# A change to a kernel

A Trainium2 kernel in Tile. Each change is traced through the code before it is run; then its result is given, and at the end why.

## The inputs

From the reference program:

~~~python
D_MODEL = 2048
BATCH = 1
SEQ = 1024
DEPTH = 1
F32 = jnp.float32
HEAD_DIM = 64
GROUP_WIDTH = D_MODEL // 4
D_MIX = 4 * GROUP_WIDTH
CONV_WIDTH = 3
RWKV_HEADS = GROUP_WIDTH // HEAD_DIM
RWKV_DECAY_RANK = 96
RWKV_A_RANK = 96
RWKV_GATE_RANK = 128
RWKV_GN_EPS = 64e-5
ATT_HEADS = GROUP_WIDTH // HEAD_DIM
ATT_KV_HEADS = max(1, ATT_HEADS // 4)
WINDOW = 128
ATT_BLOCK = 128
N_BUCKETS = 32
NEG_INF = -1e30
S5_CH = 16
S5_GROUPS = GROUP_WIDTH // S5_CH
S5_STATE = 64
N_EXPERT_GROUPS = 4
EXPERTS_PER_GROUP = 8
N_EXPERTS = N_EXPERT_GROUPS * EXPERTS_PER_GROUP
TOP_K = 2
D_EXPERT = D_MODEL // 4
MOE_BLOCK = 128
ALPHA = (2 * DEPTH) ** 0.25
BETA = (8 * DEPTH) ** -0.25
LN_EPS = 1e-5
RW_OFF = 3 * GROUP_WIDTH
RW_COLS = 3 * GROUP_WIDTH + RWKV_DECAY_RANK + RWKV_A_RANK + RWKV_GATE_RANK
ATT_OFF = RW_OFF + RW_COLS
ATT_Q = ATT_HEADS * HEAD_DIM
ATT_KV = ATT_KV_HEADS * HEAD_DIM
S5_OFF = ATT_OFF + ATT_Q + 2 * ATT_KV
N_IN = S5_OFF + GROUP_WIDTH
~~~

The reference program's inputs, by name, type and shape:

~~~text
x: float32 [1, 1024, 2048]
c: float32 [1, 2048]
w_ada: float32 [1, 2048, 12288]
b_ada: float32 [1, 12288]
ln_g: float32 [1, 2, 2048]
ln_b: float32 [1, 2, 2048]
w_in: float32 [1, 2048, 4672]
w_out: float32 [1, 2048, 2048]
conv_w: float32 [1, 3, 512]
rwkv_mu: float32 [1, 1856]
rwkv_w0: float32 [1, 512]
rwkv_w2: float32 [1, 96, 512]
rwkv_a0: float32 [1, 512]
rwkv_a2: float32 [1, 96, 512]
rwkv_g2: float32 [1, 128, 512]
rwkv_kk: float32 [1, 512]
rwkv_ka: float32 [1, 512]
rwkv_rk: float32 [1, 8, 64]
rwkv_gn_g: float32 [1, 512]
rwkv_gn_b: float32 [1, 512]
attn_sinks: float32 [1, 8]
rel_bias: float32 [32, 8]
s5_lambda_re: float32 [1, 32, 64]
s5_lambda_im: float32 [1, 32, 64]
s5_log_dt: float32 [1, 32]
s5_b_re: float32 [1, 32, 64, 16]
s5_b_im: float32 [1, 32, 64, 16]
s5_c_re: float32 [1, 32, 16, 64]
s5_c_im: float32 [1, 32, 16, 64]
s5_d: float32 [1, 32, 16]
s5_glu_w: float32 [1, 512, 512]
s5_glu_b: float32 [1, 512]
router_group_w: float32 [1, 2048, 4]
router_group_b: float32 [1, 4]
router_expert_w: float32 [1, 2048, 32]
router_expert_b: float32 [1, 32]
moe_w1: float32 [1, 32, 2048, 512]
moe_w3: float32 [1, 32, 2048, 512]
moe_w2: float32 [1, 32, 512, 2048]
~~~

## The kernel

This version passes the check below. Parts that the changes do not touch are left out, as marked.

~~~python
import math
import numpy as np
import concourse.bass as bass
import concourse.tile as tile
from concourse import mybir
from concourse.bass import ds
F32 = mybir.dt.float32
F32R = mybir.dt.float32r
I32 = mybir.dt.int32
AF = mybir.ActivationFunctionType
ALU = mybir.AluOpType
AX = mybir.AxisListType
PSUM = bass.MemoryType.PSUM
DRAM = bass.MemoryType.DRAM
D = 2048
S = 1024
HT = 512
KT = D // 128
ALPHA = 2.0 ** 0.25
LN_EPS = 1e-5
CDEC = math.exp(-0.5)
NCH = HT // 64
NEG = -1e30
NE, NOV = 32, 15
NB = NE + NOV
BIG = 1 << 16
TWO_PI = 2 * math.pi
MAGIC = 12582912.0
def _top(v, bits):
    i = np.float32(v).view(np.uint32) & np.uint32((0xFFFFFFFF << (24 - bits)) & 0xFFFFFFFF)
    return float(np.uint32(i).view(np.float32))
# ... lines 32 to 39 left out
    def rkv(i):
        return [("rkv"[j] + str(i), RW + 512 * j + 128 * i, 128) for j in range(3)]
    def conv(i):
        return [("bch"[j] + str(i), 512 * j + 128 * i, 128) for j in range(3)]
# ... lines 44 to 53 left out
GROUPS = _groups()
def _perm():
    idx = []
    for g in GROUPS:
        for _, c0, w in g:
            for c in (c0 if isinstance(c0, tuple) else (c0,)):
                idx.append((c, w // 2 if isinstance(c0, tuple) else w))
    return idx
VEC = {}
def _vec_rows():
    rows = []
    def add(name, src, parts):
        VEC[name] = len(rows)
        for a, n in parts:
            rows.append((src, a, n))
# ... lines 69 to 76 left out
VROWS = _vec_rows()
NV = len(VROWS)
# ... lines 79 to 111 left out
def _pack(d):
    at, cols, n = {}, [], 0
    for k, v in d.items():
        v = np.asarray(v, np.float32).reshape(128, -1)
        at[k] = (n, v.shape[1])
        cols.append(v)
        n += v.shape[1]
    return at, np.ascontiguousarray(np.concatenate(cols, 1))
_PER, _MIX, OH = _consts()
PER_AT, PER = _pack(_PER)
MIX_AT, MIX = _pack(_MIX)
class K:
    def __init__(s, tc, io):
        s.tc, s.nc, s.io = tc, tc.nc, io
        s.psb = {}
        s.psum = None
    def ps(s, tag, shape=(128, 512)):
        return s.psum.tile(list(shape), F32, name=tag, tag=tag, bufs=s.psb[tag])
    def t2(s, n=512, dt=F32):
        return s.M.tile([128, n], dt, name="t2", tag="t2", bufs=s.n2)
    def t4(s, n=1024):
        return s.M.tile([128, n], F32, name="t4", tag="t4", bufs=s.n4)
    def t8(s, n=2048):
        return s.M.tile([128, n], F32, name="t8", tag="t8", bufs=s.n8)
    def land(s):
        return s.LP.tile([128, 576], F32, name="land", tag="land", bufs=s.nland)
    def vc(s, name, i=0):
        j = VEC[name] + i
        return s.vecs[:, j:j + 1]
    def ln_stats(s, pool, x, tag):
        nc = s.nc
        st = pool.tile([128, 4, 6], F32, name="st" + tag, tag="st" + tag, bufs=2)
        for i in range(4):
            nc.vector.bn_stats(st[:, i], x[:, 512 * i:512 * i + 512])
        mv = pool.tile([128, 2], F32, name="mv" + tag, tag="mv" + tag, bufs=4)
        nc.vector.bn_aggr(mv, st)
        nc.vector.tensor_scalar(mv[:, 1:2], mv[:, 1:2], LN_EPS, None, op0=ALU.add)
        nc.scalar.activation(mv[:, 1:2], mv[:, 1:2], AF.Sqrt)
        nc.vector.reciprocal(mv[:, 1:2], mv[:, 1:2])
        return mv
    def norm(s, pool, out, x, tag):
        mv = s.ln_stats(pool, x, tag)
        s.nc.vector.tensor_scalar(out, x, mv[:, 0:1], mv[:, 1:2], op0=ALU.subtract, op1=ALU.mult)
    def run(s, out):
        tc, nc, io = s.tc, s.nc, s.io
        dr = s.dram = s.pool("dram", space=DRAM)
        s.hB_d = dr.tile([KT, 128, HT], F32, name="hB_d")
        s.yT_d = dr.tile([KT, 128, S], F32, name="yT_d")
        s.u_d = dr.tile([S, 512], F32, name="u_d")
        s.mod_d = dr.tile([4, D], F32, name="mod_d")
        s.F_d = dr.tile([8, 384], F32, name="F_d")
        s.F2_d = dr.tile([128, 8, 384], F32, name="F2_d")
        s.s5_tab = dr.tile([8, 128, 7, 4, 128], F32, name="s5_tab")
        s.r_d = dr.tile([S, D], F32, name="r_d")
        s.x1_d = dr.tile([S, D], F32, name="x1_d")
        s.h2_d = dr.tile([S, D], F32, name="h2_d")
        s.list_d = dr.tile([128 * NB, 4], F32, name="list_d")
        s.y_d = dr.tile([2 * S, D], F32, name="y_d")
        cp = s.cp = s.pool("const")
        s.per = cp.tile([128, PER.shape[1]], F32, name="per")
        nc.sync.dma_start(s.per, io["per"])
        s.vecs = cp.tile([128, NV], F32, name="vecs")
        nc.sync.dma_start(s.vecs, io["vecs"])
        s.c = {k: s.per[:, a:a + n] for k, (a, n) in PER_AT.items()}
        s.L = cp.tile([128, 8, 36], F32, name="logits")
        wp = s.W = tc.tile_pool(name="W", bufs=1)
# ... lines 178 to 182 left out
    def pool(s, name, **kw):
        return s.stack.enter_context(s.tc.tile_pool(name=name, bufs=1, **kw))
    def wload(s, src, width, k2):
        nc = s.nc
        with s.tc.high_priority(offset=s.prio):
            raw = s.W.tile([128, 2, 512], F32, name="wraw", tag="wraw", bufs=3)
            nc.sync.dma_start(raw[:, :, 0:width], src[256 * k2:256 * k2 + 256].rearrange("(k p) n -> p k n", p=128))
            hi = s.W.tile([128, 2, 512], F32R, name="whi", tag="whi", bufs=2)
            lo = s.W.tile([128, 2, 512], F32R, name="wlo", tag="wlo", bufs=2)
            nc.scalar.copy(hi[:, :, 0:width], raw[:, :, 0:width])
            nc.vector.tensor_sub(lo[:, :, 0:width], raw[:, :, 0:width], hi[:, :, 0:width].bitcast(F32))
        return hi, lo
    prio = 400
    def xsplit(s, src):
        nc = s.nc
        hh = s.W.tile([128, HT], F32R, name="hh", tag="hh", bufs=KT)
        hl = s.W.tile([128, HT], F32R, name="hl", tag="hl", bufs=KT)
        nc.scalar.copy(hh, src)
        nc.vector.tensor_sub(hl, src, hh.bitcast(F32))
        return hh, hl
    def mm3(s, out, a, b, start, stop):
        mm = s.nc.tensor.matmul
        mm(out, a[0], b[0], start=start, stop=False)
        mm(out, a[0], b[1], start=False, stop=False)
        mm(out, a[1], b[0], start=False, stop=stop)
# ... lines 208 to 212 left out
        src = s.io["w_in"][:, c0:c0 + width]
# ... lines 214 to 241 left out
    def token_tile(s, P, i):
        nc = s.nc
        x = P.tile([128, D], F32, name="x", tag="x", bufs=2)
        nc.sync.dma_start(x, s.io["x"][128 * i:128 * i + 128])
        s.norm(P, x, x, "x")
        return x
    def startup(s, P):
        nc, io, c = s.nc, s.io, s.c
        cs = s.cp.tile([128, KT], F32, name="cs")
        s.cs = cs
        nc.scalar.activation(cs, s.vecs[:, VEC["c"]:VEC["c"] + KT], AF.Silu)
        s.scp = s.cp.tile([128, KT], F32, name="scp")
        s.shc = s.cp.tile([128, KT], F32, name="shc")
        xs = [P.tile([128, HT], F32, name="xn", tag="xn", bufs=KT) for _ in range(KT)]
# ... lines 256 to 258 left out
                pt = s.ps("tp")
                for y in range(4):
                    nc.tensor.transpose(pt[:, 128 * y:128 * y + 128], x[:, 128 * (4 * q + y):128 * (4 * q + y) + 128], c["ident"])
# ... lines 262 to 268 left out
        for k2 in range(KT // 2):
            accm = []
            for j in range(2):
                a = P.tile([128, 256], F32, name="acm", tag="acm", bufs=2)
                for q in range(2):
                    w = P.tile([128, 8, 256], F32, name="wa", tag="wa", bufs=5)
# ... lines 275 to 282 left out
            pm = s.ps("tp")
# ... lines 284 to 290 left out
            for kk in range(2):
                k = 2 * k2 + kk
                raw = s.W.tile([128, 1024], F32, name="wraw", tag="wraw", bufs=3)
                nc.sync.dma_start(raw[:, 0:wd], io["w_in"][128 * k:128 * k + 128, 0:wd])
                hi = s.W.tile([128, 1024], F32R, name="whi", tag="whi", bufs=2)
                lo = s.W.tile([128, 1024], F32R, name="wlo", tag="wlo", bufs=2)
# ... lines 297 to 318 left out
                nc.tensor.transpose(pt[:, 128 * y:128 * y + 128], x[:, 128 * k:128 * k + 128], c["ident"])
# ... lines 320 to 323 left out
    def load_half(s, src, col0):
        r = []
        for k2 in range(KT // 2):
            raw = s.W.tile([128, 2, 512], F32, name="wraw", tag="wraw", bufs=3)
            s.nc.sync.dma_start(raw, src[2 * k2:2 * k2 + 2, :, col0:col0 + HT].rearrange("k p t -> p k t"))
            for kk in range(2):
                r.append(s.xsplit(raw[:, kk]))
        return r
    def mod_row(s, ci):
# ... lines 333 to 349 left out
        one = 0.0 if ci // 4 == 1 else 1.0
        nc.vector.scalar_tensor_tensor(b[0:1, 0:512], pm[0:1], one, b[0:1, 0:512], op0=ALU.add, op1=ALU.add)
        nc.sync.dma_start(s.mod_d[ci // 4:ci // 4 + 1, 512 * (ci % 4):512 * (ci % 4) + 512], b[0:1, 0:512])
    def emit(s, tile_, half, ap):
        s.nc.sync.dma_start(s.yT_d[tile_, :, HT * half:HT * half + HT], ap)
    def shift(s, t, idx, n, out, half):
        nc = s.nc
        nc.vector.tensor_copy(t[:n, 63:64], s.carry[:n, idx:idx + 1])
        if half == 0:
            nc.vector.tensor_copy(s.carry[:n, idx:idx + 1], t[:n, 575:576])
        d = s.t2()
        nc.vector.tensor_sub(d[:n, 0:HT], t[:n, 63:575], t[:n, 64:576])
        nc.vector.scalar_tensor_tensor(out, d[:n, 0:HT], s.vc("mu", idx)[:n], t[:n, 64:576], op0=ALU.mult, op1=ALU.add)
    def rw_lora(s, half, res):
        nc = s.nc
        s.lo = [s.LO.tile([128, HT], F32, name=f"lo{i}", tag=f"lo{i}", bufs=1) for i in range(3)]
        for i, (nm, n) in enumerate((("lw", 96), ("la", 96), ("lg", 128))):
            s.shift(res[nm], 12 + i, n, s.lo[i][:n], half)
        nc.scalar.activation(s.lo[0][:96], s.lo[0][:96], AF.Tanh)
        nc.scalar.activation(s.lo[2], s.lo[2], AF.Sigmoid)
    def rwkv(s, half, hp, res):
        nc, c, V, E = s.nc, s.c, s.nc.vector, s.nc.gpsimd
        T = lambda: s.t2()[:, 0:HT]
# ... lines 373 to 385 left out
        V.tensor_tensor_scan(cum, s.reset, sig, 0.0, op0=ALU.mult, op1=ALU.add)
# ... lines 387 to 393 left out
        DC = s.LO.tile([128, NCH], F32, name="DC", tag="DC", bufs=2)
# ... lines 395 to 407 left out
        AR = ARf.rearrange("p (a c t) -> p a c t", a=2, t=64)
        BK = BKf.rearrange("p (c a t) -> p c a t", a=2, t=64)
# ... lines 410 to 414 left out
        V.scalar_tensor_tensor(k0, a, 1.0, k0, op0=ALU.add, op1=ALU.mult)
# ... lines 416 to 421 left out
        NA = s.t4().rearrange("p (e x t) -> p e x t", e=2, t=64)
        RB = s.t8().rearrange("p (e x t) -> p e x t", e=2, t=128)
        WV = s.t4().rearrange("p (e x t) -> p e x t", e=2, t=64)
        G = s.t4().rearrange("p (q h t) -> p q h t", h=2, t=128)
# ... lines 426 to 438 left out
        nt_d = s.dram.tile([2 * NCH, 2, 32, 32], F32, name="nt_d", tag="nt_d", bufs=2)
# ... lines 440 to 442 left out
        NT = s.t4().rearrange("p (i t) -> p i t", t=32)
# ... lines 444 to 448 left out
                nc.tensor.transpose(pt[:, x * 128:(x + 1) * 128], BK[:, 4 * g + 2 * (x % 2) + x // 2].rearrange("p a t -> p (a t)"), c["ident"])
# ... lines 450 to 453 left out
                nc.tensor.transpose(pt[:, x * 128:(x + 1) * 128], vp[:, 64 * ch:64 * ch + 128], c["ident"])
            nc.scalar.copy(WV[64:128, :, 4 * g:4 * g + 4], pt[64:128].rearrange("p (e x t) -> p e x t", e=2, t=64))
        pt = s.ps("rwB")
        for q in range(NCH // 2):
            nc.tensor.transpose(pt[:, q * 128:(q + 1) * 128], AR[:, 0, 2 * q:2 * q + 2].rearrange("p c t -> p (c t)"), c["ident"])
# ... lines 459 to 466 left out
        X = s.t2(256).rearrange("p (j t) -> p j t", t=32)
        E.tensor_copy(X.rearrange("p j t -> p (j t)"), c["xinit"])
        E.memset(NT.rearrange("p i t -> p (i t)")[:, 0:1024:33], 1.0)
        for t in range(1, 32):
            tv = s.LO.tile([128, 8, 32], F32, name="tv", tag="tv", bufs=1)[:, :, 0:t + 1]
            V.tensor_tensor(tv, X[:, :, 0:t + 1], NT[:, 0:t + 1, t][:, None, :].to_broadcast([128, 8, t + 1]), op=ALU.mult)
            V.tensor_reduce(X[:, :, t], tv, axis=AX.X, op=ALU.add)
        XN = s.t2(256).rearrange("p (t j) -> p t j", t=32)
        E.tensor_copy(XN, X.rearrange("p j t -> p t j"))
        xt_d = s.dram.tile([2 * NCH, 2, 4, 8, 32], F32, name="xt_d", tag="xt_d", bufs=2)
        xn_d = s.dram.tile([4, 2 * NCH, 2, 32, 8], F32, name="xn_d", tag="xn_d", bufs=2)
# ... lines 478 to 480 left out
        XT = s.t2().rearrange("p (x t) -> p x t", t=64)
# ... lines 482 to 495 left out
        Q = s.t2(256).rearrange("p (x j) -> p x j", j=32)
# ... lines 497 to 506 left out
        XA = s.t4().rearrange("p (e x t) -> p e x t", e=2, t=64)
# ... lines 508 to 516 left out
        PT = s.t2().rearrange("p (c t) -> p c t", t=64)
        R = AR[:, 1]
# ... lines 519 to 528 left out
        py = s.ps("rwA")
# ... lines 530 to 561 left out
        nc, V = s.nc, s.nc.vector
# ... lines 563 to 586 left out
    def at_kv(s, half, res):
        nc = s.nc
        if half:
            nc.vector.tensor_copy(s.kT[:, 0:128], s.kT[:, HT:HT + 128])
            nc.vector.tensor_copy(s.vt[:, 0], s.vt[:, 4])
        nc.vector.tensor_copy(s.kT[:, 128:], res["ak"][:, 64:576])
        pv = s.ps("rwB")
        for b in range(4):
            nc.tensor.transpose(pv[:, b * 128:b * 128 + 128], res["av"][:, 64 + b * 128:64 + b * 128 + 128], s.c["ident"])
        nc.scalar.copy(s.vt[:, 1:5], pv.rearrange("p (b d) -> p b d", b=4))
    def attention(s, half, res):
        nc, c, V = s.nc, s.c, s.nc.vector
        q = [res["q" + str(i)] for i in range(4)]
        bias = s.t8().rearrange("p (h j) -> p h j", h=8)
        nc.sync.dma_start(bias, bass.AP(tensor=s.F2_d.tensor, offset=s.F2_d.offset + 127, ap=[[8 * 384 - 1, 128], [384, 8], [1, 256]]))
        yo = [s.t2()[:, 0:HT] for _ in range(4)]
        for b in range(4):
# ... lines 604 to 618 left out
            sm = s.LO.tile([128, 8, 5], F32, name="sm", tag="sm", bufs=2)
# ... lines 620 to 633 left out
            for kv in range(2):
                for kb in kbs:
                    pt = s.ps("rwB")
                    for h in range(4):
                        nc.tensor.transpose(pt[:, h * 128:h * 128 + 128], Sc[:, 4 * kv + h, kb * 128:kb * 128 + 128], c["ident"])
                    PT = s.t2()[:, 0:512]
# ... lines 640 to 646 left out
        for i in range(4):
            s.emit(8 + i, half, yo[i])
    def s5_exp(s, x, n, P):
        V = s.nc.vector
        s.s5n += 1
        k, r, y = [P.tile([128, n], F32, name=f"e{s.s5n}_{i}") for i in range(3)]
        ki = P.tile([128, n], I32, name=f"e{s.s5n}i")
# ... lines 654 to 662 left out
        V.tensor_scalar(y, y, 1.0, None, op0=ALU.add)
        V.tensor_scalar(ki, k, 127.0, 8388608.0, op0=ALU.add, op1=ALU.mult)
        V.tensor_mul(y, y, ki.bitcast(F32))
        return y
    def s5_params(s, P, keep):
        nc, c, io, V = s.nc, s.c, s.io, s.nc.vector
        s.s5n = 0
        def t(*sh):
            s.s5n += 1
            return P.tile([128, *sh], F32, name=f"p{s.s5n}")
        def kp(*sh):
            s.s5n += 1
            return keep.tile([128, *sh], F32, name=f"kp{s.s5n}")
# ... lines 676 to 740 left out
        V.tensor_scalar(zi, zi, sg, None, op0=ALU.mult)
    def s5_tables(s, gb):
        nc, c, io, V = s.nc, s.c, s.io, s.nc.vector
        E = nc.gpsimd
        gs = slice(4 * gb, 4 * gb + 4)
        T = [s.t2()[:, 0:512].rearrange("p (g q) -> p g q", g=4) for _ in range(7)]
        F = s.t4()[:, 0:960].rearrange("p (g m c) -> p g m c", g=4, c=16)
        W = s.t2()[:, 0:512].rearrange("p (g m c) -> p g m c", g=4, c=16)
        X = s.t2()[:, 0:512].rearrange("p (g m c) -> p g m c", g=4, c=16)
        par = s.t4()[:, 0:512].rearrange("p (a g c) -> p a g c", a=8, c=16)
        b1, b2, c1, c2, bS, bW, cm, w1 = [par[:, i] for i in range(8)]
        for i, nm in enumerate(("s5_b1", "s5_b2", "s5_c1", "s5_c2")):
            nc.sync.dma_start(par[:, i], io[nm][:, gs])
        bc = lambda x: x[:, gs][:, :, None].to_broadcast([128, 4, 16])
        V.tensor_mul(bS, b1, bc(s.zr))
        V.tensor_mul(w1, b2, bc(s.zi))
        V.tensor_add(bS, bS, w1)
        V.tensor_mul(bW, b2, bc(s.zr))
        V.tensor_mul(w1, b1, bc(s.zi))
        V.tensor_sub(bW, bW, w1)
        V.tensor_scalar(cm, c1, c["sgn"], -1.0, op0=ALU.mult, op1=ALU.mult)
        E.memset(F[:, :, 8:], 0.0)
        def prod(out, p1, q1, p2, q2, op):
            for g in range(4):
                pb = lambda p: p[:, :, 4 * gb + g][:, :, None].to_broadcast([128, 8, 16])
                qb = lambda q: q[:, g][:, None, :].to_broadcast([128, 8, 16])
                E.tensor_tensor(out[:, g], pb(p1), qb(q1), op=ALU.mult)
                E.tensor_tensor(X[:, g], pb(p2), qb(q2), op=ALU.mult)
            E.tensor_tensor(out, out, X, op=op)
        prod(F[:, :, 0:8], s.prv, bS, s.piv, bW, ALU.add)
        prod(W, s.prv, bW, s.piv, bS, ALU.subtract)
        for src, k in ((F, 0), (W, 1)):
            pt = s.ps("rwB")
            for x in range(4):
                nc.tensor.transpose(pt[:, x * 128:x * 128 + 128], src[:, x, 0:8].rearrange("p m c -> p (m c)"), c["ident"])
            nc.scalar.copy(T[k], pt.rearrange("p (x q) -> p x q", x=4))
        pt = s.ps("rwB")
        for x in range(4):
            for tau in range(8):
                nc.tensor.matmul(pt[:, x * 128 + tau * 16:x * 128 + tau * 16 + 16], F[:, x, 7 - tau:15 - tau].rearrange("p m c -> p (m c)"),
                                 cm[:, x], start=True, stop=True)
        nc.scalar.copy(T[4], pt.rearrange("p (x q) -> p x q", x=4))
        H = T[2].rearrange("p g (m c) -> p g m c", c=16)
        Hs = T[3].rearrange("p g (m c) -> p g m c", c=16)
# ... lines 785 to 804 left out
    def s5_run(s):
        nc, c, io, V, E = s.nc, s.c, s.io, s.nc.vector, s.nc.gpsimd
        yT = []
        uv = s.u_d.rearrange("(j t) c -> j t c", t=8)
        v4 = lambda p: p.rearrange("p (x q) -> p x q", x=4)
        H2 = lambda: v4(s.t2()[:, 0:512])
        for ct in range(4):
            Y = s.t4().rearrange("p (t c) -> p t c", c=128)
            for gh in range(2):
                gq = 2 * ct + gh
                T = [H2() for _ in range(7)]
                for k in range(7):
                    nc.sync.dma_start(T[k], s.s5_tab[gq, :, k])
                U = s.t2()[:, 0:512].rearrange("p (t c) -> p t c", c=64)
                nc.sync.dma_start(U, uv[:, :, 64 * gq:64 * gq + 64])
                db = s.LO.tile([128, 64], F32, name="db", tag="db", bufs=2)
# ... lines 821 to 827 left out
                for x in range(4):
                    nc.tensor.transpose(pu[:, x * 128:x * 128 + 128], Uc[:, x], c["ident"])
                Ut = H2()
                nc.scalar.copy(Ut, v4(pu))
                p1, p2 = s.ps("rwB"), s.ps("rwB")
                for x in range(4):
# ... lines 834 to 839 left out
                Z = H2()
# ... lines 841 to 846 left out
                V.tensor_mul(Y2[:, :, 1:], Z, T[6])
                py = s.ps("rwA")
                for x in range(4):
                    o = py[:, x * 128:x * 128 + 128]
                    nc.tensor.matmul(o, Ut[:, x], T[4][:, x], start=True, stop=False)
                    nc.tensor.matmul(o, Y1[:, x, 0:128], T[2][:, x], start=False, stop=False)
                    nc.tensor.matmul(o, Y2[:, x, 0:128], T[3][:, x], start=False, stop=True)
                pyv = py.rearrange("p (x t c) -> p x t c", x=4, c=16)
                Yv = Y[:, :, 64 * gh:64 * gh + 64].rearrange("p t (g c) -> p g t c", c=16)
                for x in range(4):
                    V.tensor_add(Yv[:, x], Yv[:, x], pyv[:, x])
            nc.scalar.activation(Y, Y, AF.Gelu_apprx_tanh)
            yt = s.t4().rearrange("p (j t) -> p j t", t=8)
            yT.append(yt)
            for tq in range(2):
                pt = s.ps("rwB")
                for x in range(4):
                    nc.tensor.transpose(pt[:, x * 128:x * 128 + 128], Y[:, 4 * tq + x], c["ident"])
                nc.scalar.copy(yt[:, :, 4 * tq:4 * tq + 4].rearrange("p j x -> p x j"), pt.rearrange("p (x j) -> p x j", x=4))
        yf = [y.rearrange("p j t -> p (j t)") for y in yT]
        for n in range(4):
            gl = s.t2()[:, 0:512].rearrange("p (k n) -> p k n", k=4)
            nc.sync.dma_start(gl, io["s5_glu_w"][:, 128 * n:128 * n + 128].rearrange("(k p) n -> p k n", p=128))
            for half in range(2):
                hs = slice(HT * half, HT * half + HT)
                pg = s.ps("rwA")
                for k in range(4):
# ... lines 874 to 878 left out
    def startup_and_mix(s):
        tc, nc, io = s.tc, s.nc, s.io
        s.gcol = [0]
        for g in GROUPS:
            s.gcol.append(s.gcol[-1] + sum(w for _, _, w in g))
        s.h = {}
        s.nland = 6
        with tc.tile_pool(name="LP", bufs=1, side=s.R) as s.LP:
            with tc.tile_pool(name="start", bufs=1, side=s.R) as P, tc.tile_pool(name="ps0", bufs=1, space=PSUM) as s.psum:
                s.psb = {"acc": 6, "tp": 2}
                res = s.startup(P)
            s.n2, s.n4, s.n8 = 12, 6, 2
            with tc.tile_pool(name="LO", bufs=1, side=s.R) as s.LO:
                mix = s.LO.tile([128, MIX.shape[1]], F32, name="mix")
# ... lines 893 to 895 left out
                with tc.tile_pool(name="s5p", bufs=1, side=s.R) as P5:
                    s.s5_params(P5, s.LO)
                with tc.tile_pool(name="M", bufs=1, side=s.R) as s.M, tc.tile_pool(name="ps1", bufs=1, space=PSUM) as s.psum:
                    s.psb = {"acc": 4, "rwA": 1, "rwB": 2, "rwS": 1}
                    s.mixers(res)
    def mixers(s, res):
        nc, io = s.nc, s.io
        s.reset = s.LO.tile([128, HT], mybir.dt.bfloat16, name="reset")
        nc.gpsimd.memset(s.reset, 1.0)
        nc.gpsimd.memset(s.reset[:, 0:HT:64], 0.0)
        s.lw = []
        for nm, n in (("rwkv_w2", 96), ("rwkv_a2", 96), ("rwkv_g2", 128)):
            t = s.LO.tile([128, 512], F32, name=nm)
            nc.sync.dma_start(t[:n], io[nm])
            s.lw.append(t)
        s.carry = s.LO.tile([128, 15], F32, name="carry")
        nc.gpsimd.memset(s.carry, 0.0)
        s.zc = s.LO.tile([128, 8], F32, name="zc")
        nc.gpsimd.memset(s.zc, 0.0)
        s.St = [s.LO.tile([128, 64], F32, name=f"St{i}") for i in range(4)]
        for t in s.St:
            nc.gpsimd.memset(t, 0.0)
        s.kT = s.LO.tile([128, 128 + HT], F32, name="kT")
        s.vt = s.LO.tile([128, 5, 128], F32, name="vt")
        s.sinks = s.LO.tile([128, 8], F32, name="sinks")
# ... lines 921 to 923 left out
        for i in range(4, 8):
            todo.append(lambda i=i: s.norm_b(i))
        for gb in range(8):
            todo.append(lambda gb=gb: s.s5_tables(gb))
            todo.append(lambda gb=gb: s.mod_row(2 * gb))
            todo.append(lambda gb=gb: s.mod_row(2 * gb + 1))
        nleft = sum(1 for _ in GROUPS) - 2 + len(GROUPS)
        for half in range(2):
# ... lines 932 to 934 left out
            for gi in range(len(GROUPS)):
                if not (half == 0 and gi < 2):
                    res.update(s.group(gi, half))
                nm = GROUPS[gi][0][0]
# ... lines 939 to 948 left out
                elif nm == "s5" and half == 1:
                    s.s5_run()
                res = {k: v for k, v in res.items() if k not in [x[0] for x in GROUPS[gi]]}
                if gi >= 1:
                    n = 3 if half == 0 else len(todo)
                    for _ in range(min(n, len(todo))):
                        todo.pop(0)()
    def out_and_route(s):
        tc, nc, io, c, V = s.tc, s.nc, s.io, s.c, s.nc.vector
        with tc.tile_pool(name="O", bufs=1, side=s.R) as O, tc.tile_pool(name="ps2", bufs=1, space=PSUM) as s.psum:
            s.psb = {"acc": 5, "tp": 2, "lg": 1}
            def row(src, nm):
                t = O.tile([128, D], F32, name=nm)
                nc.sync.dma_start(t, src.to_broadcast([128, D]))
                return t
            g1 = row(s.mod_d[0:1], "g1")
            sh2 = row(s.mod_d[1:2], "sh2")
            sc2 = row(s.mod_d[2:3], "sc2")
            lg = row(io["ln_g"][0:1], "lg1")
            lb = row(io["ln_b"][0:1], "lb1")
            wr = O.tile([128, KT, 36], F32, name="wr")
            nc.sync.dma_start(wr[:, :, 0:4], io["router_group_w"].rearrange("(k p) n -> p k n", p=128))
            nc.sync.dma_start(wr[:, :, 4:36], io["router_expert_w"].rearrange("(k p) n -> p k n", p=128))
            br = O.tile([128, 36], F32, name="br")
            nc.sync.dma_start(br[:, 0:4], io["router_group_b"].to_broadcast([128, 4]))
            nc.sync.dma_start(br[:, 4:36], io["router_expert_b"].to_broadcast([128, 32]))
            pre = O.tile([128, NB, 4], F32, name="pre")
            nc.gpsimd.memset(pre.bitcast(I32), BIG)
            nc.sync.dma_start(s.list_d.rearrange("(p b) c -> p b c", b=NB), pre)
            for half in range(2):
                y = s.load_half(s.yT_d, HT * half)
                for n in range(4):
                    acc = [s.ps("acc") for _ in range(4)]
                    ns = slice(512 * n, 512 * n + 512)
                    xs = []
                    for j in range(4):
                        x = O.tile([128, 512], F32, name="xp", tag="xp", bufs=4)
                        r0 = HT * half + 128 * j
                        nc.sync.dma_start(x, io["x"][r0:r0 + 128, ns])
                        xs.append(x)
                    for k2 in range(KT // 2):
                        hi, lo = s.wload(io["w_out"][:, ns], 512, k2)
                        for kk in range(2):
                            k = 2 * k2 + kk
                            hh, hl = y[k]
                            for j in range(4):
                                sl = slice(128 * j, 128 * j + 128)
                                s.mm3(acc[j], (hh[:, sl], hl[:, sl]), (hi[:, kk], lo[:, kk]), k == 0, k == KT - 1)
                    for j in range(4):
                        t = O.tile([128, 512], F32, name="rp", tag="rp", bufs=3)
                        V.tensor_mul(t, acc[j], g1[:, ns])
                        V.scalar_tensor_tensor(t, xs[j], ALPHA, t, op0=ALU.mult, op1=ALU.add)
                        r0 = HT * half + 128 * j
                        nc.sync.dma_start(s.r_d[r0:r0 + 128, ns], t)
                for j in range(4):
                    i = 4 * half + j
                    rows = slice(128 * i, 128 * i + 128)
                    r = O.tile([128, D], F32, name="r", tag="r", bufs=2)
                    nc.sync.dma_start(r, s.r_d[rows])
# ... lines 1008 to 1011 left out
                    h = O.tile([128, D], F32, name="h2", tag="h2", bufs=2)
# ... lines 1013 to 1017 left out
                    for q in range(4):
                        pt = s.ps("tp")
                        for x in range(4):
                            nc.tensor.transpose(pt[:, x * 128:x * 128 + 128], h[:, 128 * (4 * q + x):128 * (4 * q + x) + 128], c["ident"])
                        hT = O.tile([128, 512], F32, name="hT", tag="hT", bufs=2)
                        nc.scalar.copy(hT, pt)
                        for x in range(4):
                            k = 4 * q + x
# ... lines 1026 to 1028 left out
    def route(s, P):
        nc, c, V, L = s.nc, s.c, s.nc.vector, s.L
        n = [0]
        def t(*shape, dt=F32):
            n[0] += 1
            return P.tile([128, *shape], dt, name=f"ro{n[0]}")
        def first(eq, m, w):
            sc = t(8, m)
            V.tensor_tensor(sc, eq, c["desc"][:, None, 0:m].to_broadcast([128, 8, m]), op=ALU.mult)
            mx = t(8)
            V.tensor_reduce(mx, sc, axis=AX.X, op=ALU.max)
            V.tensor_tensor(w, sc, mx[:, :, None].to_broadcast([128, 8, m]), op=ALU.is_equal)
        def top(v, m, w):
            mx = t(8)
            V.tensor_reduce(mx, v, axis=AX.X, op=ALU.max)
            eq = t(8, m)
            V.tensor_tensor(eq, v, mx[:, :, None].to_broadcast([128, 8, m]), op=ALU.is_equal)
            first(eq, m, w)
            return mx
# ... lines 1048 to 1053 left out
        gv = t(8)
        V.tensor_reduce(gv, ge, axis=AX.X, op=ALU.add)
        V.reciprocal(gv, gv)
        ev, tmp = t(8, 8), t(8, 8)
        for g in range(4):
            o = og[:, :, g:g + 1].to_broadcast([128, 8, 8])
            V.tensor_mul(ev if g == 0 else tmp, L[:, :, 4 + 8 * g:12 + 8 * g], o)
            if g:
                V.tensor_add(ev, ev, tmp)
        oe = [t(8, 8), t(8, 8)]
        m1 = top(ev, 8, oe[0])
        e2 = t(8, 8)
        V.scalar_tensor_tensor(e2, oe[0], -3.0e38, ev, op0=ALU.mult, op1=ALU.add)
        m2 = top(e2, 8, oe[1])
        w = t(8, 2)
# ... lines 1069 to 1072 left out
        V.tensor_scalar(q, d, 1.0, None, op0=ALU.add)
# ... lines 1074 to 1080 left out
        M = t(8, 32)
# ... lines 1082 to 1084 left out
        for i in range(8):
            V.tensor_add(Mc[:, i + 1], Mc[:, i], M[:, i])
        f = lambda a: a.rearrange("p a b -> p (a b)")
        pp = s.ps("tp")
        nc.tensor.matmul(pp[:, 0:256], c["tri"], f(M), start=True, stop=False)
        nc.tensor.matmul(pp[:, 0:256], c["ones"], f(Mc[:, 0:8]), start=False, stop=True)
        pc = s.ps("tp")
        nc.tensor.matmul(pc[:, 0:32], c["ones"], Mc[:, 8], start=True, stop=True)
        pos = t(8, 32)
# ... lines 1094 to 1098 left out
        nb = t(32)
        V.tensor_reduce(nb, gt, axis=AX.X, op=ALU.add)
        one = t(32)
        V.memset(one, 1.0)
        ci = t(32)
        V.tensor_tensor_scan(ci, one, nb, 0.0, op0=ALU.mult, op1=ALU.add)
        cx = t(32)
        V.tensor_sub(cx, ci, nb)
        le = t(NOV, 32)
        V.tensor_tensor(le, ci[:, None, :].to_broadcast([128, NOV, 32]), c["iota"][:, 0:NOV, None].to_broadcast([128, NOV, 32]), op=ALU.is_le)
        es = t(NOV + 1)
        V.tensor_reduce(es[:, 0:NOV], le, axis=AX.X, op=ALU.add)
        V.tensor_copy(es[:, NOV:], ci[:, 31:32])
        V.tensor_scalar(es[:, 0:NOV], es[:, 0:NOV], 31.0, None, op0=ALU.min)
        s.es = s.cp.tile([128, NOV + 1], I32, name="es")
        V.tensor_copy(s.es, es)
        stores = []
        for j in range(2):
            a = t(8, 32)
            pj, ei, cv = t(8), t(8), t(8)
            for src, dst in ((pos, pj), (c["iota"][:, None, 0:32].to_broadcast([128, 8, 32]), ei), (cx[:, None, :].to_broadcast([128, 8, 32]), cv)):
                V.tensor_mul(a, Oh[j], src)
                V.tensor_reduce(dst, a, axis=AX.X, op=ALU.add)
            ov = t(8)
            V.tensor_scalar(ov, pj, 128.0, None, op0=ALU.is_ge)
            bq = t(8, 7)
            V.tensor_tensor(bq, pj[:, :, None].to_broadcast([128, 8, 7]), c["thr1"][:, None, :].to_broadcast([128, 8, 7]), op=ALU.is_gt)
            pb = t(8)
            V.tensor_reduce(pb, bq, axis=AX.X, op=ALU.add)
            rw = t(8)
            V.scalar_tensor_tensor(rw, pb, -128.0, pj, op0=ALU.mult, op1=ALU.add)
            t1 = t(8)
            V.tensor_add(t1, cv, pb)
# ... lines 1132 to 1134 left out
            V.tensor_add(t1, t1, ei)
            sl = t(8)
            V.scalar_tensor_tensor(sl, rw, float(NB), t1, op0=ALU.mult, op1=ALU.add)
            si = t(8, dt=I32)
            V.tensor_copy(si, sl)
            pay = t(8, 4)
            pi = pay.bitcast(I32)
            V.memset(pay, 0.0)
            V.tensor_copy(pi[:, :, 0], c["tok"])
            V.tensor_scalar(pi[:, :, 1], c["tok"], 2.0, float(j), op0=ALU.mult, op1=ALU.add)
            V.tensor_copy(pay[:, :, 2], w[:, :, j])
            for i in range(8):
                st = nc.gpsimd.indirect_dma_start(out=s.list_d, out_offset=bass.IndirectOffsetOnAxis(ap=si[:, i:i + 1], axis=0),
                                                  in_=pay[:, i], in_offset=None)
                for o in stores:
                    s.tc.declare_no_dep(st.ins, o.ins, reason="each slot is one assignment's")
                stores.append(st)
        s.lst = s.cp.tile([128, NB, 4], F32, name="lst")
        nc.sync.dma_start(s.lst.rearrange("p b c -> p (b c)"), s.list_d.rearrange("(p b) c -> p (b c)", b=NB))
    def gather(s, xg, idx):
        s.nc.gpsimd.indirect_dma_start(out=xg, out_offset=None, in_=s.h2_d, in_offset=bass.IndirectOffsetOnAxis(ap=idx, axis=0),
                                       bounds_check=S - 1, oob_is_err=False)
    def esplit(s, raw):
        nc = s.nc
        hi = s.EP.tile([128, 2048], F32R, name="ehi", tag="ehi", bufs=2)
        lo = s.EP.tile([128, 2048], F32R, name="elo", tag="elo", bufs=2)
        nc.scalar.copy(hi, raw)
        nc.vector.tensor_sub(lo, raw, hi.bitcast(F32))
        return hi, lo
    def eload(s, w1, w3, w2):
        nc = s.nc
        rw = []
        def load(src):
            r = s.ER.tile([128, 2048], F32, name="eraw", tag="eraw", bufs=9)
            nc.sync.dma_start(r if src.shape[0] == 128 else r.rearrange("p (k n) -> p k n", k=4),
                              src if src.shape[0] == 128 else src.rearrange("(k p) n -> p k n", p=128))
            rw.append(r)
        for q in range(4):
            for w in (w1, w3):
                load(w[512 * q:512 * q + 512])
        for q in range(4):
            load(w2[128 * q:128 * q + 128])
        return rw
    def ex_x(s, xg):
        nc, c, P = s.nc, s.c, s.EP
        xh = P.tile([128, 16, 128], F32R, name="xh", tag="xh", bufs=2)
        xl = P.tile([128, 16, 128], F32R, name="xl", tag="xl", bufs=2)
        for q in range(4):
            pt = s.ps("tp")
            for x in range(4):
                nc.tensor.transpose(pt[:, x * 128:x * 128 + 128], xg[:, (4 * q + x) * 128:(4 * q + x) * 128 + 128], c["ident"])
            f = lambda a: a[:, 4 * q:4 * q + 4].rearrange("p k n -> p (k n)")
            nc.scalar.copy(f(xh), pt)
            nc.vector.tensor_sub(f(xl), pt, f(xh).bitcast(F32))
        return xh, xl
    def ex_h(s, x, rw, ph, qs):
        for q in qs:
            for j in range(2):
                hi, lo = s.esplit(rw[2 * q + j])
                for y in range(4):
                    k = 4 * q + y
                    sl = slice(512 * y, 512 * y + 512)
                    s.mm3(ph[j], (x[0][:, k], x[1][:, k]), (hi[:, sl], lo[:, sl]), k == 0, k == 15)
    def ex_act(s, ph):
        nc, c, P = s.nc, s.c, s.EP
        a = P.tile([128, 512], F32, name="act", tag="act", bufs=2)
        nc.scalar.activation(a, ph[0], AF.Silu)
        nc.vector.tensor_mul(a, a, ph[1])
        pt = s.ps("tp")
        for x in range(4):
            nc.tensor.transpose(pt[:, x * 128:x * 128 + 128], a[:, x * 128:x * 128 + 128], c["ident"])
        ah = P.tile([128, 4, 128], F32R, name="ah", tag="ah", bufs=2)
        al = P.tile([128, 4, 128], F32R, name="al", tag="al", bufs=2)
        f = lambda a: a.rearrange("p k n -> p (k n)")
        nc.scalar.copy(f(ah), pt)
        nc.vector.tensor_sub(f(al), pt, f(ah).bitcast(F32))
        return ah, al
    def ex_y(s, a, rw, lst):
        nc, P = s.nc, s.EP
        py = [s.ps("y") for i in range(4)]
        for k in range(4):
            hi, lo = s.esplit(rw[8 + k])
            for i in range(4):
                sl = slice(512 * i, 512 * i + 512)
                s.mm3(py[i], (a[0][:, k], a[1][:, k]), (hi[:, sl], lo[:, sl]), k == 0, k == 3)
        yo = P.tile([128, 2048], F32, name="yo", tag="yo", bufs=2)
        for i in range(4):
            sl = slice(512 * i, 512 * i + 512)
            nc.vector.scalar_tensor_tensor(yo[:, sl], py[i], lst[:, 2:3], s.g2[:, sl], op0=ALU.mult, op1=ALU.mult)
        return nc.gpsimd.indirect_dma_start(out=s.y_d, out_offset=bass.IndirectOffsetOnAxis(ap=lst[:, 1:2].bitcast(I32), axis=0), in_=yo,
                                            in_offset=None, bounds_check=2 * S - 1, oob_is_err=False)
    def experts_and_end(s, out):
        tc, nc, io, V = s.tc, s.nc, s.io, s.nc.vector
        w1, w3, w2 = io["moe_w1"], io["moe_w3"], io["moe_w2"]
        with tc.tile_pool(name="ER", bufs=1) as s.ER, tc.tile_pool(name="EP", bufs=1, side=s.R) as s.EP, \
                tc.tile_pool(name="ps3", bufs=1, space=PSUM) as s.psum:
            s.psb = {"h": 3, "y": 4, "tp": 1}
            P = s.EP
            s.g2 = P.tile([128, D], F32, name="g2")
            nc.sync.dma_start(s.g2, s.mod_d[3:4].to_broadcast([128, D]))
            xgs = [P.tile([128, D], F32, name=f"xg{i}") for i in range(2)]
            for x in xgs:
                nc.gpsimd.memset(x, 0.0)
            prev, stores = None, []
            for e in range(NE + 1):
                if e < NE:
                    rw = s.eload(w1[e], w3[e], w2[e])
                    s.gather(xgs[e % 2], s.lst[:, e, 0:1].bitcast(I32))
                    x = s.ex_x(xgs[e % 2])
                    ph = [s.ps("h"), s.ps("h")]
                    s.ex_h(x, rw, ph, (0,))
                if prev:
                    stores.append(s.ex_y(*prev))
                    for o in stores[:-1]:
                        tc.declare_no_dep(stores[-1].ins, o.ins, reason="each row is one assignment's")
                if e < NE:
                    s.ex_h(x, rw, ph, (1, 2, 3))
                    prev = (s.ex_act(ph), rw, s.lst[:, e])
            f1, f3, f2 = [w.rearrange("e k n -> (e k) n") for w in (w1, w3, w2)]
            nov = nc.values_load(s.es[0:1, NOV:NOV + 1], min_val=0, max_val=NOV)
            with tc.For_i(0, nov) as i:
                ev = nc.sync.value_load(s.es[0:1, ds(i, 1)], min_val=0, max_val=NE - 1)
                lt = P.tile([128, 4], F32, name="lt")
                V.tensor_copy(lt, s.lst.rearrange("p b c -> p (b c)")[:, ds(4 * i + 4 * NE, 4)])
                rw = s.eload(f1[ds(ev * D, D)], f3[ds(ev * D, D)], f2[ds(ev * 512, 512)])
                s.gather(xgs[0], lt[:, 0:1].bitcast(I32))
                x = s.ex_x(xgs[0])
                ph = [s.ps("h"), s.ps("h")]
                s.ex_h(x, rw, ph, range(4))
                s.ex_y(s.ex_act(ph), rw, lt)
        with tc.tile_pool(name="F", bufs=1) as P:
            lg = P.tile([128, D], F32, name="lg2")
            lb = P.tile([128, D], F32, name="lb2")
            nc.sync.dma_start(lg, io["ln_g"][1:2].to_broadcast([128, D]))
            nc.sync.dma_start(lb, io["ln_b"][1:2].to_broadcast([128, D]))
            for i in range(8):
                rows = slice(128 * i, 128 * i + 128)
                x1 = P.tile([128, D], F32, name="x1", tag="x1", bufs=3)
                nc.sync.dma_start(x1, s.x1_d[rows])
                y = P.tile([128, 2, D], F32, name="y", tag="y", bufs=3)
                nc.sync.dma_start(y, s.y_d[256 * i:256 * i + 256].rearrange("(p j) d -> p j d", j=2))
                nc.gpsimd.tensor_tensor(y[:, 0], y[:, 0], y[:, 1], op=ALU.add)
                V.scalar_tensor_tensor(x1, x1, ALPHA, y[:, 0], op0=ALU.mult, op1=ALU.add)
                mv = s.ln_stats(P, x1, "f")
                V.scalar_tensor_tensor(x1, x1, mv[:, 0:1], lg, op0=ALU.subtract, op1=ALU.mult)
                V.scalar_tensor_tensor(x1, x1, mv[:, 1:2], lb, op0=ALU.mult, op1=ALU.add)
                nc.sync.dma_start(out[rows], x1)
def build(tc, io, out):
    from contextlib import ExitStack
    with ExitStack() as st:
        k = K(tc, io)
        k.stack = st
        k.R = "right"
        k.run(out)
def arrays(inp):
    C = np.ascontiguousarray
# ... lines 1291 to 1303 left out
    a["w_out"] = np.concatenate([w[:1024]] + [w[1024 + 64 * h:1088 + 64 * h] for i in range(4) for h in (i, i + 4)] + [w[1536:]], 0)
    st = lambda p, q: C(np.concatenate([p, q], 0))
    lr, li = inp["s5_lambda_re"][0].T, inp["s5_lambda_im"][0].T
    a["s5_lr"], a["s5_li"] = st(lr, lr), st(li, li)
    br, bi = [inp[k][0].transpose(1, 0, 2) for k in ("s5_b_re", "s5_b_im")]
    cr, ci = [inp[k][0].transpose(2, 0, 1) for k in ("s5_c_re", "s5_c_im")]
    a["s5_b1"], a["s5_b2"], a["s5_c1"], a["s5_c2"] = st(br, bi), st(bi, br), st(cr, ci), st(ci, cr)
    v = np.zeros((NV, 128), np.float32)
    for i, (src, c0, n) in enumerate(VROWS):
        v[i, :n] = inp[src].reshape(-1)[c0:c0 + n]
    a["vecs"] = C(v.T)
    a["per"], a["mix"], a["oh"] = PER, MIX, OH
    return {k: C(v) for k, v in a.items()}
def kernel(**inputs):
    import concourse.bacc as bacc
    from concourse.bass_utils import run_bass_kernel_spmd
    inp = {k: np.asarray(v) for k, v in inputs.items()}
    arr = arrays(inp)
    nc = bacc.Bacc("TRN2", target_bir_lowering=False, num_devices=1)
    io = {k: nc.dram_tensor("in_" + k, v.shape, F32, kind="ExternalInput").ap() for k, v in arr.items()}
    out = nc.dram_tensor("out", (S, D), F32, kind="ExternalOutput").ap()
    with tile.TileContext(nc) as tc:
        build(tc, io, out)
    r = run_bass_kernel_spmd(nc, [{"in_" + k: v for k, v in arr.items()}], core_ids=[0])
    return r.results[0]["out"].reshape(1, S, D)
~~~

## The check

Each version is built for the chip and then run in the instruction-level simulator with its race detector on. The run must end, and the outputs must be finite and agree with the reference within bounds. A version can fail by a data race, a semaphore race, a deadlock, NaN or inf, wrong values, a read of memory that it has not written, or a refusal by the build. The simulator fills memory that was never written with NaN and refuses most reads of bytes that still belong to an earlier tile. Tile gives a tile its slot at its first write; tiles of one tag take their slots in the order in which the code first writes them, while other ready work may be reordered; a deadlock over slots is found when the kernel is built. The race detector takes semaphore waits and drains, with what follows from them, as order. Queue order serves between TensorE's matmuls and transposes, except in the row-tile case below; on another engine it does not order a compute instruction's write after an earlier compute instruction's read, whatever the distance. It also counts as data races, when nothing orders them, two engines on one PSUM bank and 32-partition quadrant, reads included; two matmuls from different row tiles of one tiling mode into one bank and quadrant; and two Pool instructions in which different Q7 cores both read or both write the same 16 partitions, the cores being counted from each operand's start partition. A wait on an engine's compute instruction covers its earlier compute instructions. Most reads of SBUF or PSUM bytes last written under another tensor's name are refused, padding included.

## Change 1, to the kernel above

~~~diff
--- before.py
+++ after.py
@@ -1154,114 +1154,119 @@
     def gather(s, xg, idx):
         s.nc.gpsimd.indirect_dma_start(out=xg, out_offset=None, in_=s.h2_d, in_offset=bass.IndirectOffsetOnAxis(ap=idx, axis=0),
                                        bounds_check=S - 1, oob_is_err=False)
-    def esplit(s, raw):
+    def eraw(s, src):
         nc = s.nc
-        hi = s.EP.tile([128, 2048], F32R, name="ehi", tag="ehi", bufs=2)
-        lo = s.EP.tile([128, 2048], F32R, name="elo", tag="elo", bufs=2)
-        nc.scalar.copy(hi, raw)
-        nc.vector.tensor_sub(lo, raw, hi.bitcast(F32))
+        r = s.ER.tile([128, 2048], F32, name="eraw", tag="eraw", bufs=s.nraw)
+        nc.sync.dma_start(r.rearrange("p (k n) -> p k n", k=4), src.rearrange("(k p) n -> p k n", p=128))
+        hi = s.EP.tile([128, 2048], F32R, name="ehi", tag="ehi", bufs=s.nsp)
+        lo = s.EP.tile([128, 2048], F32R, name="elo", tag="elo", bufs=s.nsp)
+        nc.scalar.copy(hi, r)
+        nc.vector.tensor_sub(lo, r, hi.bitcast(F32))
         return hi, lo
-    def eload(s, w1, w3, w2):
-        nc = s.nc
-        rw = []
-        def load(src):
-            r = s.ER.tile([128, 2048], F32, name="eraw", tag="eraw", bufs=9)
-            nc.sync.dma_start(r if src.shape[0] == 128 else r.rearrange("p (k n) -> p k n", k=4),
-                              src if src.shape[0] == 128 else src.rearrange("(k p) n -> p k n", p=128))
-            rw.append(r)
-        for q in range(4):
-            for w in (w1, w3):
-                load(w[512 * q:512 * q + 512])
-        for q in range(4):
-            load(w2[128 * q:128 * q + 128])
-        return rw
-    def ex_x(s, xg):
-        nc, c, P = s.nc, s.c, s.EP
-        xh = P.tile([128, 16, 128], F32R, name="xh", tag="xh", bufs=2)
-        xl = P.tile([128, 16, 128], F32R, name="xl", tag="xl", bufs=2)
-        for q in range(4):
+    def ex_x(s, xg, x, qs):
+        nc, c = s.nc, s.c
+        xh, xl = x
+        for q in qs:
             pt = s.ps("tp")
-            for x in range(4):
-                nc.tensor.transpose(pt[:, x * 128:x * 128 + 128], xg[:, (4 * q + x) * 128:(4 * q + x) * 128 + 128], c["ident"])
+            for y in range(4):
+                nc.tensor.transpose(pt[:, y * 128:y * 128 + 128], xg[:, (4 * q + y) * 128:(4 * q + y) * 128 + 128], c["ident"])
             f = lambda a: a[:, 4 * q:4 * q + 4].rearrange("p k n -> p (k n)")
             nc.scalar.copy(f(xh), pt)
             nc.vector.tensor_sub(f(xl), pt, f(xh).bitcast(F32))
-        return xh, xl
-    def ex_h(s, x, rw, ph, qs):
-        for q in qs:
-            for j in range(2):
-                hi, lo = s.esplit(rw[2 * q + j])
-                for y in range(4):
-                    k = 4 * q + y
-                    sl = slice(512 * y, 512 * y + 512)
-                    s.mm3(ph[j], (x[0][:, k], x[1][:, k]), (hi[:, sl], lo[:, sl]), k == 0, k == 15)
-    def ex_act(s, ph):
-        nc, c, P = s.nc, s.c, s.EP
-        a = P.tile([128, 512], F32, name="act", tag="act", bufs=2)
-        nc.scalar.activation(a, ph[0], AF.Silu)
-        nc.vector.tensor_mul(a, a, ph[1])
+    def ex_h(s, b, q, j):
+        hi, lo = s.eraw(b["w"][j][512 * q:512 * q + 512])
+        for y in range(4):
+            k = 4 * q + y
+            sl = slice(512 * y, 512 * y + 512)
+            s.mm3(b["ph"][j], (b["x"][0][:, k], b["x"][1][:, k]), (hi[:, sl], lo[:, sl]), k == 0, k == 15)
+    def ex_act(s, b):
+        nc, a = s.nc, b["a"]
+        nc.scalar.activation(a, b["ph"][0], AF.Silu)
+        nc.vector.tensor_mul(a, a, b["ph"][1])
+    def ex_at(s, b):
+        nc, c, P, a = s.nc, s.c, s.EP, b["a"]
         pt = s.ps("tp")
         for x in range(4):
             nc.tensor.transpose(pt[:, x * 128:x * 128 + 128], a[:, x * 128:x * 128 + 128], c["ident"])
-        ah = P.tile([128, 4, 128], F32R, name="ah", tag="ah", bufs=2)
-        al = P.tile([128, 4, 128], F32R, name="al", tag="al", bufs=2)
-        f = lambda a: a.rearrange("p k n -> p (k n)")
-        nc.scalar.copy(f(ah), pt)
-        nc.vector.tensor_sub(f(al), pt, f(ah).bitcast(F32))
-        return ah, al
-    def ex_y(s, a, rw, lst):
+        ah = P.tile([128, 512], F32R, name="ah", tag="ah", bufs=2)
+        al = P.tile([128, 512], F32R, name="al", tag="al", bufs=2)
+        nc.scalar.copy(ah, pt)
+        nc.vector.tensor_sub(al, pt, ah.bitcast(F32))
+        b["at"] = ah, al
+    def ex_y(s, b):
         nc, P = s.nc, s.EP
-        py = [s.ps("y") for i in range(4)]
-        for k in range(4):
-            hi, lo = s.esplit(rw[8 + k])
-            for i in range(4):
-                sl = slice(512 * i, 512 * i + 512)
-                s.mm3(py[i], (a[0][:, k], a[1][:, k]), (hi[:, sl], lo[:, sl]), k == 0, k == 3)
+        ah, al = b["at"]
+        lst = b["lst"]
         yo = P.tile([128, 2048], F32, name="yo", tag="yo", bufs=2)
         for i in range(4):
+            hi, lo = s.eraw(b["w"][2][:, 512 * i:512 * i + 512])
+            py = s.ps("y")
+            for k in range(4):
+                sl, a = slice(512 * k, 512 * k + 512), slice(128 * k, 128 * k + 128)
+                s.mm3(py, (ah[:, a], al[:, a]), (hi[:, sl], lo[:, sl]), k == 0, k == 3)
             sl = slice(512 * i, 512 * i + 512)
-            nc.vector.scalar_tensor_tensor(yo[:, sl], py[i], lst[:, 2:3], s.g2[:, sl], op0=ALU.mult, op1=ALU.mult)
-        return nc.gpsimd.indirect_dma_start(out=s.y_d, out_offset=bass.IndirectOffsetOnAxis(ap=lst[:, 1:2].bitcast(I32), axis=0), in_=yo,
-                                            in_offset=None, bounds_check=2 * S - 1, oob_is_err=False)
+            nc.vector.scalar_tensor_tensor(yo[:, sl], py, lst[:, 2:3], s.g2[:, sl], op0=ALU.mult, op1=ALU.mult)
+        st = nc.gpsimd.indirect_dma_start(out=s.y_d, out_offset=bass.IndirectOffsetOnAxis(ap=lst[:, 1:2].bitcast(I32), axis=0), in_=yo,
+                                          in_offset=None, bounds_check=2 * S - 1, oob_is_err=False)
+        for o in s.stores:
+            s.tc.declare_no_dep(st.ins, o.ins, reason="each row is one assignment's")
+        s.stores.append(st)
+    def ex_block(s, n, w, prev):
+        b = {"w": w, "x": s.xs[n % 2], "a": s.acts[n % 2], "lst": s.lst[:, n], "ph": [s.ps("h"), s.ps("h")]}
+        xg, xn = s.xgs[(n + 1) % 2], s.xs[(n + 1) % 2]
+        if n + 1 < NB:
+            s.gather(xg, s.lst[:, n + 1, 0:1].bitcast(I32))
+        s.ex_h(b, 0, 0)
+        s.ex_h(b, 0, 1)
+        if prev:
+            s.ex_at(prev)
+        s.ex_h(b, 1, 0)
+        if prev:
+            s.ex_y(prev)
+        s.ex_h(b, 1, 1)
+        for q in (2, 3):
+            for j in range(2):
+                s.ex_h(b, q, j)
+                if n + 1 < NB:
+                    s.ex_x(xg, xn, (2 * (q - 2) + j,))
+        s.ex_act(b)
+        return b
     def experts_and_end(s, out):
         tc, nc, io, V = s.tc, s.nc, s.io, s.nc.vector
         w1, w3, w2 = io["moe_w1"], io["moe_w3"], io["moe_w2"]
+        s.nraw, s.nsp = 8, 3
         with tc.tile_pool(name="ER", bufs=1) as s.ER, tc.tile_pool(name="EP", bufs=1, side=s.R) as s.EP, \
                 tc.tile_pool(name="ps3", bufs=1, space=PSUM) as s.psum:
-            s.psb = {"h": 3, "y": 4, "tp": 1}
+            s.psb = {"h": 4, "y": 2, "tp": 2}
             P = s.EP
             s.g2 = P.tile([128, D], F32, name="g2")
             nc.sync.dma_start(s.g2, s.mod_d[3:4].to_broadcast([128, D]))
-            xgs = [P.tile([128, D], F32, name=f"xg{i}") for i in range(2)]
-            for x in xgs:
+            s.xgs = [P.tile([128, D], F32, name=f"xg{i}") for i in range(2)]
+            for x in s.xgs:
                 nc.gpsimd.memset(x, 0.0)
-            prev, stores = None, []
-            for e in range(NE + 1):
-                if e < NE:
-                    rw = s.eload(w1[e], w3[e], w2[e])
-                    s.gather(xgs[e % 2], s.lst[:, e, 0:1].bitcast(I32))
-                    x = s.ex_x(xgs[e % 2])
-                    ph = [s.ps("h"), s.ps("h")]
-                    s.ex_h(x, rw, ph, (0,))
-                if prev:
-                    stores.append(s.ex_y(*prev))
-                    for o in stores[:-1]:
-                        tc.declare_no_dep(stores[-1].ins, o.ins, reason="each row is one assignment's")
-                if e < NE:
-                    s.ex_h(x, rw, ph, (1, 2, 3))
-                    prev = (s.ex_act(ph), rw, s.lst[:, e])
+            s.stores = []
+            s.gather(s.xgs[0], s.lst[:, 0, 0:1].bitcast(I32))
+            s.xs = [[P.tile([128, 16, 128], F32R, name=f"x{h}{i}") for h in "hl"] for i in range(2)]
+            s.acts = [P.tile([128, 512], F32, name=f"act{i}") for i in range(2)]
+            s.ex_x(s.xgs[0], s.xs[0], range(4))
+            b = None
+            for e in range(NE):
+                b = s.ex_block(e, (w1[e], w3[e], w2[e]), b)
             f1, f3, f2 = [w.rearrange("e k n -> (e k) n") for w in (w1, w3, w2)]
             nov = nc.values_load(s.es[0:1, NOV:NOV + 1], min_val=0, max_val=NOV)
-            with tc.For_i(0, nov) as i:
-                ev = nc.sync.value_load(s.es[0:1, ds(i, 1)], min_val=0, max_val=NE - 1)
-                lt = P.tile([128, 4], F32, name="lt")
-                V.tensor_copy(lt, s.lst.rearrange("p b c -> p (b c)")[:, ds(4 * i + 4 * NE, 4)])
-                rw = s.eload(f1[ds(ev * D, D)], f3[ds(ev * D, D)], f2[ds(ev * 512, 512)])
-                s.gather(xgs[0], lt[:, 0:1].bitcast(I32))
-                x = s.ex_x(xgs[0])
-                ph = [s.ps("h"), s.ps("h")]
-                s.ex_h(x, rw, ph, range(4))
-                s.ex_y(s.ex_act(ph), rw, lt)
+            def end(b):
+                s.ex_at(b)
+                s.ex_y(b)
+            def more(i, b):
+                if i == NOV:
+                    return end(b)
+                with tc.If(nov > i) as cmp:
+                    ev = nc.sync.value_load(s.es[0:1, i:i + 1], min_val=0, max_val=NE - 1)
+                    w = f1[ds(ev * D, D)], f3[ds(ev * D, D)], f2[ds(ev * 512, 512)]
+                    more(i + 1, s.ex_block(NE + i, w, b))
+                with cmp.Else():
+                    end(b)
+            more(0, b)
         with tc.tile_pool(name="F", bufs=1) as P:
             lg = P.tile([128, D], F32, name="lg2")
             lb = P.tile([128, D], F32, name="lb2")
~~~

### Trace

1. The diff, hunk by hunk.
   - `esplit` and `eload` become `eraw`: tag `eraw` gets `s.nraw`=8 slots instead of 9, and tags `ehi`/`elo` get `s.nsp`=3 instead of 2. Each tile is 8 KiB per partition.
   - `ex_x` fills given tiles for given `qs`, tag `tp`.
   - `ex_h` does one (q, j) pair. `ex_act` writes a fixed `acts` tile. `ex_at` transposes it into `ah`/`al`.
   - `ex_y` loads w2 by column blocks, uses one `y` bank at a time, and declares no dependence against every earlier store.
   - `ex_block` is new. It gathers block n+1 and runs the second product of block n-1 inside block n.
   - `experts_and_end`: PSUM tags become h 4, y 2, tp 2. Fixed tiles `xg0/1`, `xh0`, `xl0`, `xh1`, `xl1`, `act0/1` are used. `For_i` is replaced by 15 nested `tc.If`/`Else`.

2. Does memory hold it? ER is 8*8 = 64 KiB. EP is ehi+elo 48, g2 8, xg 16, xs 32, acts 4, ah+al 2*2*2 = 8, yo 16, so 132 KiB. The sum is 196 KiB, against 188 KiB plus `lt` before. The Trainium skill's SBUF page gives about 208 KiB usable, so about 12 KiB remain for the const pool. Its visible tiles are `logits` 1152 B, `lst` 47*16 = 752 B, `es` 64 B and three 64 B tiles. The width of `per` and `NV` come from lines left out, so that total cannot be formed. Growth is 8 KiB. The entries of `per` that the printed lines use (ident, tri, ones, iota, desc, thr1, tok) are mostly 128 columns or fewer, and nothing printed points to 12 KiB. PSUM is 4+2+2 = 8 banks, exactly all of them.

3. Are the weights laid out right? In `ex_h`, `src` is [512, 512], rearranged to p k n with k=4, and column block y holds rows 512q+128y. The matmul uses `k = 4*q + y` with `sl = 512*y`, which matches. In `ex_y`, `b["w"][2][:, 512*i:512*i+512]` is [512, 512] and block k holds rows 128k. `ah[:, a]` with a = 128k is the transpose of activation columns 128k. Both contract over rows 128k to 128k+127, and `py` is output columns 512i. The start flag is at k == 0 and the stop flag at k == 3 (k == 15 in `ex_h`). The two `ph` groups and each `py` own a whole bank, so one group's `first_mm` clears nothing of another. This closes.

4. First trips. Before the loop, both xg tiles are zeroed, `xgs[0]` is gathered with `lst[:, 0]`, and `ex_x(s.xgs[0], s.xs[0], range(4))` fills xs[0].
   - Block 0 reads xs[0], gathers `xgs[1]` with `lst[:, 1]`, and runs `ex_x(xg, xn, (2 * (q - 2) + j,))` for values 0, 1, 2, 3. All 16 chunks of xs[1] are written. It ends with act0.
   - Block 1 reads xs[1] and gathers `xgs[0]` after block 0's setup reads. `ex_at(prev)` reads act0, and block 1 itself writes act1.
   - A middle trip, n=17: it reads xs[1] and act0 of block 16, and writes xs[0], last read by block 16's matmuls. Each reuse is an ordinary tracked tile access, so Tile puts the wait there.

5. Is a PSUM or rotating tile live where its slot might be wanted? Tag `h` holds 2 tiles per block and both are last read in `ex_act(b)` at the end of that block. Four slots allow two blocks at once. `tp` is read by the ACT copy and the DVE subtract, then freed. `y` is freed by the `scalar_tensor_tensor` into `yo`. `ah`/`al` are made after `ex_h(b, 0, 1)` and read in `ex_y(prev)`; 2 slots suffice.

6. Can slots form a cycle? In code order, each `eraw` is loaded, split and consumed before the next is needed. With 3 split slots, the fourth `ehi` waits on matmuls of the first. Those wait on xs, which was finished in the previous block, or on `ah`, made before this `ex_y`. A `y` slot waits on DVE writing `yo`, whose slot waits on the store two blocks back. Every wait points backward in code order, so reordered ready work cannot close a ring.

7. The boundary at n=31. Block 31 gathers `lst[:, 32]` even when `nov` is 0. `list_d` was filled whole with BIG from `pre`, so unused entries are 65536, above `bounds_check=S - 1`, and those rows keep their finite earlier contents. Their stores use index 65536 above 2*S-1 and are dropped. Weight 2 of such an entry is the bit pattern 65536 read as fp32, a tiny finite number. No NaN arises.

8. The nested blocks. `more(i, b)` with i=0: under `nov > 0` it loads `es[0]`, builds dynamic slices, and runs block 32 with prev 31. `lst[:, 32]` equals the old offset 4*0+4*NE. The Else branch runs `end(b)` for block 31. At i=7 it is block 39 with prev 38. At i=14 it is block 46, where `n + 1 < NB` is 47 < 47, false, so no gather or `ex_x` occurs; then `more(15, b)` calls `end` on block 46. For each `nov` from 0 to 15, exactly one `end` runs, on block 31+nov, and every earlier block's second product ran inside its successor.

9. Does Python state leak between branches? Inside the If, `ex_at(prev)` sets `b["at"]`. The Else then calls `s.ex_at(b)`, which makes new `ah`/`al` before `ex_y` reads them, so the branch never reads the other's tiles. What crosses an If is `b["a"]`, `b["x"]`, `xgs`, `b["w"]` and `b["lst"]`. The first three are fixed tiles with no rotating slot. `b["w"][2]` uses `ev` of the enclosing level, loaded before that inner If on the sync engine, which also issues the DMA. `ph` does not cross.

10. Are registers a problem? Each `ev` is used in its own block, in the next block's `ex_y`, and in the next level's Else. Outer values are not used deeper than that, so few live at once under register allocation. `nov` lives throughout, as it did for the loop bound. `value_load` bounds 0..31 hold through the `31.0 ... ALU.min` line.

11. Is `y_d` ordered? `declare_no_dep` covers store against store only. Real rows are distinct assignments (2*token+j), and each list entry belongs to one block, so no two executed stores share a row. Some pairs sit in opposite branches and never both run. The final read `s.y_d[256 * i:...]` has no exemption and needs all stores. The `yo` slot reuse against an outstanding store is tracked on `yo` itself. How the builder keeps exemptions across nested Ifs is not printed; a retained edge would only slow it.

12. Legality of operands. The `scalar_tensor_tensor` has one PSUM tensor (`py`), as does `tensor_mul(a, a, b["ph"][1])`, within the PSUM page's one-input rule. Pool touches only SBUF and DRAM. `ah`/`al` are F32R, written by ACT and DVE as before. Default-tagged tiles have distinct names, so no two share a slot.

13. Weighing. No fault follows from the printed lines. The riskiest new access is `end(b)` in an Else branch reading `b["w"][2]` and `b["a"]` from the enclosing level; `s.ex_at(b)` and the enclosing `value_load` close it. What stays uncertain is the 15-deep If nest with cross-branch exemptions, and the unformed const total. The forecast is a pass.

Verdict before the run: it passes the check (chance of passing: 72 in 100).

### Result

The version passed the check.

## Why change 1 passed

A near version produced NaN or inf:

~~~text
NonfiniteError: y_d_68 has 94208 nan elements, 17.96875%
~~~

From that version to this one (the hunks that bear on the fault; 4 others are left out):

~~~diff
--- before.py
+++ after.py
@@ -1252,24 +1247,25 @@
             s.stores = []
             s.gather(s.xgs[0], s.lst[:, 0, 0:1].bitcast(I32))
-            x, b = [], None
-            s.ex_x(s.xgs[0], x, range(4))
+            s.xs = [[P.tile([128, 16, 128], F32R, name=f"x{h}{i}") for h in "hl"] for i in range(2)]
+            s.acts = [P.tile([128, 512], F32, name=f"act{i}") for i in range(2)]
+            s.ex_x(s.xgs[0], s.xs[0], range(4))
+            b = None
             for e in range(NE):
-                b = s.ex_block(e, (w1[e], w3[e], w2[e]), x, b)
-                x = b["xn"]
+                b = s.ex_block(e, (w1[e], w3[e], w2[e]), b)
             f1, f3, f2 = [w.rearrange("e k n -> (e k) n") for w in (w1, w3, w2)]
             nov = nc.values_load(s.es[0:1, NOV:NOV + 1], min_val=0, max_val=NOV)
+            def end(b):
+                s.ex_at(b)
+                s.ex_y(b)
             def more(i, b):
                 if i == NOV:
-                    s.ex_at(b)
-                    s.ex_y(b)
-                    return
+                    return end(b)
                 with tc.If(nov > i) as cmp:
                     ev = nc.sync.value_load(s.es[0:1, i:i + 1], min_val=0, max_val=NE - 1)
                     w = f1[ds(ev * D, D)], f3[ds(ev * D, D)], f2[ds(ev * 512, 512)]
-                    more(i + 1, s.ex_block(NE + i, w, b["xn"], b))
+                    more(i + 1, s.ex_block(NE + i, w, b))
                 with cmp.Else():
-                    s.ex_at(b)
-                    s.ex_y(b)
-            s.ex_at(b); s.ex_y(b)
+                    end(b)
+            more(0, b)
         with tc.tile_pool(name="F", bufs=1) as P:
             lg = P.tile([128, D], F32, name="lg2")
~~~

The riskiest spot is the overflow blocks past `NE`. `s.y_d` starts unwritten, and each of its 2*S rows is written only by the `ex_y` store of the block that holds its assignment. The final loop reads all the rows, 256 at a time. The line that keeps this right is `more(0, b)`: it enters the nest, runs block `NE + i` for each `nov > i`, and ends exactly once, on block 31+nov.

The near version defined `more` but never called it, and closed with `s.ex_at(b); s.ex_y(b)`. Only blocks 0 to 31 stored rows, so every assignment beyond an expert's first 128 stayed unwritten.

The message fits: 94208 / 2048 = 46 whole rows, and 94208 / 0.1796875 = 524288 = 256 * 2048, one final-loop read of `y_d`. That the 46 are overflow assignments is likely; the message names only `y_d_68`.

The deciding rule comes from the check's own terms: memory never written holds NaN. The other edits make the `xh`, `xl` and `act` tiles fixed ones, allocated once before the loop; how the near version allocated them is in hunks left out. In the near version no tile crossed an `If`, since none was traced. Whether rotating tiles would survive the nest is not run.

On a chip. No chip run of this version is shown, and a pass in the simulator leaves that open.

The trace in hindsight. Step 8 decided it: it counted blocks for `nov` 0 to 15 and found one `end` on each path, which is the coverage the near version lacked. The trace never said outright that an unwritten `y_d` row would be NaN; step 11 noted only that the final read needs all stores. Recounted: 64 + 132 = 196 KiB, 8 PSUM banks, and 47 < 47 ends the gathers at block 46. Step 2 rested on left-out widths of `per` and `NV`, and on a guess that `per` entries are small. Step 10 on registers and step 11 on exemptions across branches rested on unprinted builder behaviour. The pass settles that the version fits, that the 15-deep nest builds, and that the checker accepts the cross-branch exemptions in the run made.

To carry over. When a runtime loop of overflow blocks becomes a recursive nest of branches, check that the recursion is actually called, and that for each count every block's output rows are stored before the read of the whole buffer.
